# A change to a kernel

A Trainium2 kernel in raw Bass. Each change is traced through the code before it is run; then its result is given, and at the end why.

## The inputs

From the reference program:

~~~python
D_MODEL = 1024
BATCH = 1
SEQ = 512
DEPTH = 1
HEAD_DIM = 64
DSA_HEADS = 8
DIFF_HEADS = 4
DIFF_DIM = 64
IDX_HEADS = 8
IDX_DIM = 64
TOPK_MAX = 256
D_FF = 4 * D_MODEL
ROPE_THETA = 10000.0
EPS = 1e-6
Q_BLOCK = 128
NEG = -1e30
DSA_W = DSA_HEADS * HEAD_DIM
DIFF_W = DIFF_HEADS * 2 * DIFF_DIM
MIX_W = DSA_W + DIFF_W
IN_SIZES = (DSA_W, DSA_W, DSA_W,
            IDX_HEADS * IDX_DIM, IDX_DIM, IDX_HEADS,
            DIFF_W, DIFF_W, DIFF_W)
IN_COLS = int(sum(IN_SIZES))
SPLIT_POINTS = tuple(int(v) for v in np.cumsum(IN_SIZES)[:-1])
f32 = jnp.float32
N_HEADS_ATTN = 8
N_KV_HEADS = 2
HEAD_DIM_ATTN = 64
ATTN_GROUP = N_HEADS_ATTN // N_KV_HEADS
WINDOW = 128
ATTN_BLOCK = WINDOW
N_REL_BUCKETS = 32
REL_MAX_DISTANCE = 128
N_HEADS_MLSTM = 4
HEAD_DIM_MLSTM = 128
MLSTM_CHUNK = 64
CONV_WIDTH = 5
ATTN_Q_W = N_HEADS_ATTN * HEAD_DIM_ATTN
ATTN_KV_W = N_KV_HEADS * HEAD_DIM_ATTN
MLSTM_W = N_HEADS_MLSTM * HEAD_DIM_MLSTM
MLSTM_GATE_W = 2 * 2 * N_HEADS_MLSTM
def setup_inputs(seed=0):
    out = dict(first_inputs(seed))
    for name, value in second_inputs(seed + 1).items():
        if name != "x":
            out[name + "_2"] = value
    return out
def setup_inputs(seed=0):
    import zlib
    import numpy as np
    out = dict(_drawn_inputs(seed))
    spreads = {}
    factors = {'g_post_mix': 2.721,
     'g_pre_mlp': 2.857,
     'g_post_mlp': 2.903,
     'lambda_q1': 8.0,
     'norm1_g_2': 8.0,
     'attn_q_gain_2': 8.0,
     'attn_k_gain_2': 8.0,
     'attn_sink_2': 8.0,
     'rel_bias_table_2': 2.926,
     'mlstm_conv_b_2': 64.0,
     'mlstm_out_gain_2': 8.0,
     'merge_b_2': 8.0,
     'norm2_g_2': 4.714,
     'b_router_group_2': 5.27,
     'b_router_expert_2': 7.163}
    for name, (base, spread) in spreads.items():
        noise = np.random.default_rng([zlib.crc32(name.encode()), seed]).standard_normal(out[name].shape)
        drawn = base * np.exp(spread * noise) if base else spread * noise
        out[name] = __import__('jax').numpy.asarray(drawn.astype(out[name].dtype))
    for name, factor in factors.items():
        out[name] = (out[name] * factor).astype(out[name].dtype)
    return out
~~~

## The kernel

This version passes the check below. Parts that the changes do not touch are left out, as marked.

~~~python
import math
from contextlib import ExitStack
import numpy as np
import concourse.bass as bass
from concourse import mybir
F32 = mybir.dt.float32
I32 = mybir.dt.int32
ALU = mybir.AluOpType
ACT = mybir.ActivationFunctionType
AX = mybir.AxisListType
P = 128
D = 1024
SEQ = 512
NT = SEQ // P
KT = D // P
# ... lines 16 to 24 left out
LAM_INIT = 0.8 - 0.6 * math.exp(-0.3 * 0)
CONV = 5
DM = 128
MROWS = 36
NE, NG, EPG = 32, 4, 8
BLK = 64
NBLK = -(-SEQ // BLK)
N_SMALL = 15
MAXJOBS = 2 * SEQ // BLK
TURN = 5
ROUND = 1.5 * 2.0 ** 23
FIXED = 4
DOUBLE_AT = (6, 12, 18, 24)
DOUBLES = len(DOUBLE_AT)
STATIC = NE + DOUBLES
BLOCKS = STATIC + MAXJOBS + 2
def block_order():
    plain = iter(range(FIXED + DOUBLES, NE))
    order = []
    for q in range(NE):
        if q in DOUBLE_AT:
            t = DOUBLE_AT.index(q)
            order += [(q, FIXED + t), (q, NE + t)]
        else:
            order.append((q, q if q < FIXED else next(plain)))
# ... lines 50 to 62 stand in the diff
    order = list(dict.fromkeys(uses))
    order.remove(FIXED_DOWN)
    return order[:N_PLACES] + [FIXED_DOWN] + order[N_PLACES:]
LOADS = by_first_use(piece_uses())
GIVEN_UP = list(dict.fromkeys(reversed(piece_uses())))[::-1]
SPLIT = LOADS[N_PLACES:N_PLACES + 2]
PLACE = {m: m for m in LOADS[:N_PLACES]}
COUNT = {m: 1 for m in LOADS[:N_PLACES]}
FOLLOWS = {}
for at, m in enumerate(LOADS[N_PLACES:]):
    FOLLOWS[m] = GIVEN_UP[at]
    PLACE[m] = PLACE[FOLLOWS[m]]
    COUNT[m] = COUNT[FOLLOWS[m]] + (2 if m in SPLIT else 1)
QA, KA, VA, QI, KI, WI, QD, KD, VD = 0, 512, 1024, 1536, 2048, 2112, 2120, 2632, 3144
QA2, KVA2, QM, KM, VM, OM, GM, MG = 0, 512, 768, 1280, 1792, 2304, 2816, 2832
def build(nc, io, out):
    ctx = ExitStack()
    with ctx:
        def sb(name, shape, dt=F32):
            return ctx.enter_context(nc.sbuf_tensor(name, shape, dt))
        def sem(name):
            return ctx.enter_context(nc.semaphore(name))
        ps = ctx.enter_context(nc.psum_tensor("ps", [P, 8, 512], F32))
        W = sb("W", [P, 8 * 4096 + 8 * 516])
        ring = [W[:, s * 4096:(s + 1) * 4096] for s in range(2)]
# ... lines 88 to 253 left out
        r_gm, r_low, r_v1, r_v2, r_dv, r_x2 = (work(NT) for _ in range(6))
        r_gd, r_ge, r_eq4, r_hg = (work(NT, NG) for _ in range(4))
        r_e, r_e2, r_eq8, r_h1, r_h2 = (work(NT, EPG) for _ in range(5))
# ... lines 257 to 259 left out
        r_two, r_jobs, r_near, r_far = (work(NE) for _ in range(4))
        r_one, r_ord, r_neg, r_move = (work(NE - FIXED) for _ in range(4))
# ... lines 262 to 305 left out
        gb_load = sem("gb_load")
# ... lines 307 to 320 left out
        lam_dot, lam_exp = sem("lam_dot"), sem("lam_exp")
        score_done, masked, negmax = sem("score_done"), sem("masked"), sem("negmax")
        exp_done, prob_ready = sem("exp_done"), sem("prob_ready")
        probT_done, pt_ready, pv_done = sem("probT_done"), sem("pt_ready"), sem("pv_done")
        o_sq, o_ss, o_std, o_evac = sem("o_sq"), sem("o_ss"), sem("o_std"), sem("o_evac")
        y_done, x_ready = sem("y_done"), sem("x_ready")
        ysumsq, ystd = sem("ysumsq"), sem("ystd")
        gates_raw, gate_abs, gate_rows = sem("gates_raw"), sem("gate_abs"), sem("gate_rows")
        conv_in, conv_done, qk_ready = sem("conv_in"), sem("conv_done"), sem("qk_ready")
        vone_done = sem("vone_done")
        vext_done, va2_done, sig_done = sem("vext_done"), sem("va2_done"), sem("sig_done")
        sq_done, ssb_done, hstd_done, qkn_done, kdup_done = (
            sem("sq_done"), sem("ssb_done"), sem("hstd_done"), sem("qkn_done"), sem("kdup_done"))
        btab_done, bline_ready, bline_store, bias_load = (
            sem("btab_done"), sem("bline_ready"), sem("bline_store"), sem("bias_load"))
        onehot_load = sem("onehot_load")
        grow_done, grow_evac, scan_done, gcol_done, acol_ready, em_ready = (
            sem("grow_done"), sem("grow_evac"), sem("scan_done"), sem("gcol_done"), sem("acol_ready"),
            sem("em_ready"))
        mb_done, nmd_done, wexp_done, qk_done, sw_done, num_done, hsum_done = (
            sem("mb_done"), sem("nmd_done"), sem("wexp_done"), sem("qk_done"), sem("sw_done"),
            sem("num_done"), sem("hsum_done"))
        mnorm_done = sem("mnorm_done")
        gate_sig, u_done = sem("gate_sig"), sem("u_done")
        gate_prod, gate_kept, gate_read = sem("gate_prod"), sem("gate_kept"), sem("gate_read")
# ... lines 346 to 367 stand in the diff
        G1 += [("ki", 1, 0, kiT), ("rope", ASIDE, 0, qdT[:, 0, :])]
        G1 += [("wi", ASIDE, 0, None)]
        N_IDX_FROM = len(G1)
        G1 += [("rope", ASIDE, c, qdT[:, c, :]) for c in range(1, 4)]
        G1 += [("rope", 2, c, kdT[:, c, :]) for c in range(4)]
        G1 += [("val", 3, i, vd[:, i, :]) for i in range(NT)]
        BESIDE1 = len(G1)
        for chunk, dst in ((4, qaT), (5, kaT)):
            G1 += [("rope", chunk, c, dst[:, c, :]) for c in range(4)]
        G1 += [("val", 6, i, va[:, i, :]) for i in range(NT)]
        def bank1(g):
            return 4 + g % 4 if g < BESIDE1 else 4 + g % 2
        def count1(g, kinds):
            return sum(G1[n][0] in kinds for n in range(g + 1))
        def piece(a):
            return (BESIDE1 + a // 2, a % 2) if a < 24 else None
        def group_over(a):
            return piece(a)[0] if a >= 0 and piece(a) and piece(a)[1] else None
        b = C_P2
        G2 = [("vm", b, i) for i in range(NT)]
        C_GATES = b + 1
        G2 += [("knorm", b + 1, 0), ("va2", b + 1, 0), ("va2", b + 1, 1)]
        G2 += [("qnorm", b + 2, c) for c in range(4)]
        BESIDE = len(G2)
        G2 += [("conv", b + 3, c) for c in range(4)] + [("conv", b + 4, c) for c in range(4)]
# ... lines 393 to 446 left out
        for half in range(2):
# ... lines 448 to 477 left out
                return up_kept, c + 2
            return up_read, 7 * (c - 1) + READ_BY[PRODUCTS[p - 1]]
        GATE_READ = dict(P2=1, P6=2, P3=4, P7=5, P4=7)
        def gate_bank(n):
            return 5 if n < 14 else 4 + (n - 14) % 4
        DOWN_BANK = dict(P1=0, P2=1, P5=2, P6=3, P3=4, P7=5, P4=6)
        T_PRE, T_MIX, T_MLP, T_N1, T_BR, T_N2 = range(6)
        NORM = {T_PRE: 0, T_MLP: 1, T_N1: 2, T_N2: 3}
        def turn_bank(n, i, half):
            if n in (T_MIX, T_MLP):
                return 2 + half
            if n == T_PRE:
                return (2 * i + half) % 7
            if n == T_BR:
                return i
            return (2 * i + half) % 4
        TURNS1 = [(T_MIX, 0), (T_MIX, 1), (T_MIX, 2), (T_MLP, 0), (T_MIX, 3), (T_MLP, 1), (T_MLP, 2), (T_MLP, 3)]
        def turned_by(n, i):
            if n in (T_MIX, T_MLP):
                return 8 + sum(len(turned_halves(a)) for a, _ in TURNS1[:TURNS1.index((n, i)) + 1])
            return {T_PRE: 0, T_N1: 20, T_BR: 28, T_N2: 32}[n] + len(turned_halves(n)) * (i + 1)
        def turned_halves(n):
            return (1,) if n in (T_MIX, T_BR) else (0, 1)
        def out_bank(i):
# ... lines 502 to 508 stand in the diff
        def given_up(m):
            q, j = divmod(FOLLOWS[m], 3)
            return ex["down" if j == 2 else "gu"], last_of(q) + 1
        assert STATIC % 2 == 0
        block = ctx.enter_context(nc.Block())
        @block.sync
        def _(sp):
            for i in range(NT):
                sp.dma_start(x[:, i, :], io["x"][0, i * P:(i + 1) * P, :]).then_inc(x_load[i], 16)
            def load(c, src):
                if c >= 2:
                    sp.wait_ge(*chunk_done[c - 2])
                k, n = src.shape[1], src.shape[2]
                dst = kv_view(c) if c == C_GATES else ring_view(c, k, n)
                sp.dma_start(dst, src).then_inc(ring_load[c % 2], 16)
            def up_cols(at):
                return io["w_up"][0][:, at].rearrange("(k p) c -> p k c", p=P)
            for c in range(2):
                load(c, chunks[c])
            def bcast(src):
                return src.partition_broadcast(P)
            smalls = []
            def small_in(dst, src):
                smalls.append(dst)
# ... lines 533 to 578 left out
            for half in range(2):
# ... lines 580 to 584 left out
                wa = ring[c % 2][:, 0:2048].rearrange("p (k n) -> p k n", k=4)
                wm = ring[c % 2][:, 2048:4096].rearrange("p (k n) -> p k n", k=4)
                for kv, sm in enumerate((ring_load[c % 2], branch_load)):
                    sp.dma_start(wa[64 * kv:64 * kv + 64], io["w_branch_attn_2"][0][256 * kv:256 * kv + 256, cols]
# ... lines 589 to 600 left out
            fixed(6)
            sp.wait_ge(w_sums, 85)
            sp.wait_ge(y_done, 18 + 2 * WO.index("M5"))
            fixed(3)
            fixed(4)
            sp.wait_ge(t_sums, 45)
            sp.wait_ge(y_done, 18 + 2 * WO.index("M3"))
            fixed(7)
            sp.wait_ge(y_done, 18 + 2 * WO.index("M7"))
            fixed(5)
            for i in range(NT):
                sp.wait_ge(x_ready, WO_FINAL[i])
                sp.dma_start(out[0, i * P:(i + 1) * P, :], x[:, i, :]).then_inc(out_store, 16)
            sp.wait_ge(y_done, 18 + 2 * WO.index("M6"))
            fixed(8)
            sp.wait_ge(logits_done, 5)
            fixed(9)
            sp.wait_ge(row_scaled, NT)
            sp.wait_ge(out_store, 16 * NT)
            sp.wait_ge(first_cols, 2)
            fixed(10)
            def expert_at(q):
                at = next(b for r, b in ORDER if r == q) - FIXED
                return sp.value_load(placed[0:1, at:at + 1], min_val=0, max_val=NE - 1)
            def part_of(m, which, half):
# ... lines 626 to 632 stand in the diff
            part_of(SPLIT[1], which[FIXED], 0).then_inc(piece_load[PLACE[SPLIT[1]]], 16)
            sp.wait_ge(ex["gu"], 1)
            part_of(SPLIT[0], SPLIT[0] // 3, 1).then_inc(piece_load[PLACE[SPLIT[0]]], 16)
            part_of(SPLIT[1], which[FIXED], 1).then_inc(piece_load[PLACE[SPLIT[1]]], 16)
            for m in LOADS[N_PLACES + 2:]:
                q, j = divmod(m, 3)
                if q not in which:
                    which[q] = expert_at(q)
                sp.wait_ge(*given_up(m))
                if m not in HALVED:
                    sp.dma_start(weights(m), source[j][which[q]]).then_inc(piece_load[PLACE[m]], 16)
                elif j == 2:
                    for half in range(2):
                        part_of(m, which[q], half).then_inc(down_half[half], 16)
                elif j == 0:
# ... lines 648 to 659 stand in the diff
                        ks = slice(4 * half, 4 * half + 4)
                        for q in range(2):
                            sp.dma_start(again[q][:, ks, :], source[q][which][:, ks, :]).then_inc(ov[nm_], 16)
                    sp.wait_ge(ex["down"], j + STATIC)
                    sp.dma_start(again[2], source[2][which]).then_inc(ov["wd"], 16)
                sp.wait_ge(rows_out, n * 16 + 16 * STATIC)
                sp.sem_inc(fetches, 1)
            sp.wait_ge(rows_out, 16 * STATIC)
            sp.wait_ge(out_store, 16 * NT)
        @block.gpsimd
        def _(pool):
            step = [0]
            def then(ins):
                step[0] += 1
                ins.then_inc(zero_ready, 1)
                pool.wait_ge(zero_ready, step[0])
            pool.memset(epsc[:, :], EPS).then_inc(const_ready, 1)
            for t, v in ((ident, 0.0), (cmask, 0.0), (fmask, 0.0), (ones, 0.0)):
                then(pool.memset(t[:, :], v))
            then(pool.affine_select(out=ident[:, :], in_=ident[:, :], compare_op=ALU.not_equal, fill=1.0,
                                    base=0, pattern=[[-1, P]], channel_multiplier=1))
            then(pool.affine_select(out=cmask[:, 384:512], in_=cmask[:, 384:512], compare_op=ALU.is_ge, fill=NEG,
                                    base=0, pattern=[[-1, P]], channel_multiplier=1))
            then(pool.affine_select(out=fmask[:, :], in_=fmask[:, :], compare_op=ALU.is_ge, fill=NEG,
# ... lines 684 to 694 left out
            pool.dma_start(gb[:, :], io["g_post_mix"].partition_broadcast(P).rearrange("p o d -> p (o d)")).then_inc(gb_load, 16)
# ... lines 696 to 698 left out
            pool.dma_start(gb[:, :], io["g_post_mlp"].partition_broadcast(P).rearrange("p o d -> p (o d)")).then_inc(gb_load, 16)
# ... lines 700 to 714 left out
                if c in (1, 2):
                    pool.wait_ge(gate_prod, 7 * c - 1)
                pool.tensor_tensor(s1_, a21, a22, ALU.add).then_inc(w_sums, 1)
                pool.wait_ge(w_sums, 64 + 4 * c + 1)
                pool.tensor_tensor(s2_, s1_, a11, ALU.subtract).then_inc(w_sums, 1)
                pool.wait_ge(w_sums, 64 + 4 * c + 2)
                pool.tensor_tensor(s4_, a12, s2_, ALU.subtract).then_inc(w_sums, 1)
                pool.wait_ge(gate_prod, 7 * c + 3)
                pool.tensor_tensor(s1_, a11, a21, ALU.subtract).then_inc(w_sums, 1)
                pool.wait_ge(w_sums, 64 + 4 * c + 4)
            b11, b12, b21, b22 = (hT[:, 4 * k:4 * k + 4, 256 * t:256 * t + 256] for k in range(2) for t in range(2))
            pool.wait_ge(pv_done, N_UNITS1 + NT)
            pool.wait_ge(scan_done, 1)
            gate_h_sum(0, b12, b11)
            gate_h_sum(1, b22, gate_h[0])
            gate_h_sum(2, b22, b12)
            gate_h_sum(3, gate_h[1], b21)
            for c in range(3):
                gate_w_sums(c)
            pool.wait_ge(num_done, 8)
            pool.wait_ge(wexp_done, 56)
            gate_w_sums(3)
            pool.wait_ge(hsum_done, 8)
            pool.wait_ge(gate_prod, 20)
# ... lines 739 to 745 stand in the diff
            pool.wait_ge(ring_load[C_WO2 % 2], 16 * (C_WO2 // 2 + 1))
            out_sum("M4", wo_b(1, 0), wo_b(0, 0), ALU.subtract)
            pool.wait_ge(u_done, 8)
            then(pool.memset(allone[:, :], 1.0))
            then(pool.memset(ltri[:, :], 0.0))
            pool.affine_select(out=ltri[:, :], in_=ltri[:, :], compare_op=ALU.is_ge, fill=1.0,
                               base=0, pattern=[[-1, P]], channel_multiplier=1).then_inc(masks_ready, 1)
            nall = NG + NE
# ... lines 754 to 760 stand in the diff
            out_sum("M3", wo_b(0, 1), wo_b(1, 1), ALU.subtract)
            out_sum("M7", wo_b(1, 0), wo_b(1, 1), ALU.add)
            out_sum("M1", wo_b(0, 0), wo_b(1, 1), ALU.add)
            out_sum("M6", wo_b(0, 0), wo_b(0, 1), ALU.add)
            pool.wait_ge(ids_ready, 1)
            for s in range(2):
                pool.wait_ge(h_store[s], 16 * (NT // 2))
            def gather_tokens(s):
                pool.sem_inc(fetches, 1)
                pool.indirect_dma_start(out=xs[0:BLK, s, :], out_offset=None, in_=h_dram,
                                        in_offset=bass.IndirectOffsetOnAxis(ap=idcol[:, s:s + 1], axis=0),
                                        bounds_check=SEQ - 1, oob_is_err=False).then_inc(gather[s], 16)
            nth = [0]
            def index_column(col_, b):
                nth[0] += 1
                pool.tensor_copy(idcol[:, col_:col_ + 1], row_ids[:, b:b + 1]).then_inc(idcol_ready, 1)
                pool.wait_ge(idcol_ready, nth[0])
            def block_at(n):
                return ORDER[n][1] if n < STATIC else n
            def fetch(n, s, turned):
                if turned > 0:
                    pool.wait_ge(ex["xt"], turned)
                index_column(s, block_at(n))
                gather_tokens(s)
            def add_rows(s):
                pool.sem_inc(fetches, 1)
                pool.indirect_dma_start(out=out[0], out_offset=bass.IndirectOffsetOnAxis(ap=idcol[:, 2 + s:3 + s], axis=0),
                                        in_=ys[0:BLK, s, :], in_offset=None, bounds_check=SEQ - 1, oob_is_err=False,
                                        compute_op=ALU.add).then_inc(rows_out, 16)
            def spread(n):
                last = n == STATIC - 1
# ... lines 792 to 798 stand in the diff
                    index_column(2 + n % 2, block_at(n))
                if n:
                    pool.wait_ge(rows_out, 16 * n)
                add_rows(n % 2)
            for n in range(2, 5):
# ... lines 804 to 809 stand in the diff
            base = nth[0]
            pool.wait_ge(job_ready, 1)
            n = pool.value_load(njobs[0:1, 0:1], min_val=0, max_val=MAXJOBS)
            with pool.If(n > 0):
                with pool.Fori(0, n) as j:
                    pool.wait_ge(ex["xt"], j + STATIC)
                    pool.tensor_copy(idcol[:, 0:1], row_ids[:, bass.ds(j + (STATIC + 2), 1)]).then_inc(idcol_ready, 1)
                    pool.wait_ge(idcol_ready, j * 2 + (base + 1))
                    gather_tokens(0)
                    pool.wait_ge(ex["ys"], j + (STATIC + 1))
                    pool.tensor_copy(idcol[:, 2:3], row_ids[:, bass.ds(j + STATIC, 1)]).then_inc(idcol_ready, 1)
                    pool.wait_ge(idcol_ready, j * 2 + (base + 2))
                    pool.wait_ge(rows_out, j * 16 + 16 * STATIC)
                    add_rows(0)
        @block.tensor
        def _(pe):
            free_when = {}
            def take(*banks):
                for b in banks:
                    if b in free_when:
                        pe.wait_ge(*free_when.pop(b))
            pe.wait_ge(const_ready, 2)
            turns = [0]
            def turn(n, tiles=range(NT)):
                for i in tiles:
# ... lines 835 to 871 left out
            def dense1(g, parts):
                kind, c, j, _ = G1[g]
# ... lines 874 to 938 left out
            def scores(step):
                for un in step:
                    for c, (q, k, _) in enumerate(un["maps"]):
# ... lines 942 to 1201 left out
            def window_pairs():
                def scores(p):
                    if p < 4:
                        pe.wait_ge(qkn_done, 2 + p)
                    for un in PAIRS[p]:
                        m = un["m"]
                        q, k, _ = un["maps"][0]
# ... lines 1209 to 1353 left out
            pe.wait_ge(wr_scaled, 1)
# ... lines 1355 to 1383 left out
            for _ in range(9):
                pe.matmul(ps[:, 6, :], ident[:, :], cmask[:, :], start=True, stop=True)
            pe.wait_ge(masks_ready, 1)
# ... lines 1387 to 1423 left out
            def gate_up(s, w, ks=range(KT)):
                for k in ks:
                    for part in range(2):
                        ins = pe.matmul(ps[64 * part:64 * part + 64, 2, :], xsT[s][:, k, :], w[part][:, k, :],
                                        start=(k == 0), stop=(k == KT - 1))
                if KT - 1 in ks:
                    ins.then_inc(ex["gu"], 1)
                return ins
# ... lines 1432 to 1436 left out
            def down(w, arrived=None):
                for k in range(4):
                    if arrived is not None and k % 2 == 0:
                        pe.wait_ge(arrived[k // 2], 16)
                    for half in range(2):
                        ins = pe.matmul(ps[64 * half:64 * half + 64, 4, :], hidT[:, k, :],
                                        w[:, k, half * 512:(half + 1) * 512], start=(k == 0), stop=(k == 3))
                ins.then_inc(ex["down"], 1)
            def turn_rows(n):
                pe.wait_ge(ex["hid"], n + 1)
                turn_hidden()
            def block_down(n):
                q, _ = ORDER[n]
                pe.wait_ge(ex["hT"], n + 1)
                if n:
                    pe.wait_ge(ex["ys"], n)
                if 3 * q + 2 in HALVED:
                    down(weights(3 * q + 2), down_half)
                else:
                    pe.wait_ge(*loaded(3 * q + 2))
                    down(weights(3 * q + 2))
            for n, (q, _) in enumerate(ORDER):
                s = n % 2
                pe.wait_ge(ex["xT"], n + 1)
                w = [weights(3 * q), weights(3 * q + 1)]
                if 3 * q not in HALVED:
# ... lines 1463 to 1485 stand in the diff
            pe.wait_ge(job_ready, 1)
            n = pe.value_load(njobs[0:1, 0:1], min_val=0, max_val=MAXJOBS)
            with pe.If(n > 0):
# ... lines 1489 to 1495 stand in the diff
                    turn_tokens(0)
                    turn_rows(j + STATIC)
                    pe.wait_ge(ex["hT"], j + (STATIC + 1))
                    pe.wait_ge(ov["wd"], j * 16 + 16)
                    pe.wait_ge(last_rows, 1)
                    pe.wait_ge(ex["ys"], j + STATIC)
                    down(again[2])
        @block.scalar
        def _(act):
            steps = [0]
            def then(ins):
                steps[0] += 1
                ins.then_inc(ac, 1)
                act.wait_ge(ac, steps[0])
            def sumsq(tmp, src, out_col, done, n_done):
                act.activation(tmp, src, ACT.Square, accum_out=out_col).then_inc(done, 1)
                act.wait_ge(done, n_done)
            def norm(n, i):
                q = 4 * NORM[n] + i
                if n == T_PRE:
                    act.wait_ge(x_load[i], 32 if i == 1 else 16)
                else:
                    act.wait_ge(x_ready, WO_FINAL[i] if n == T_N2 else {T_MLP: 0, T_N1: 4}[n] + i + 1)
                sumsq(scratch if n == T_MLP else ptb[:, :, :], x[:, i, :].rearrange("p (a b) -> p a b", a=2), ss[:, q:q + 1], sumsq_done, q + 1)
# ... lines 1520 to 1554 left out
            def dense1(g):
                kind, _, _, dst = G1[g]
# ... lines 1557 to 1659 left out
            def dense(n):
                nonlocal qn
                kind, _, c = G2[n]
# ... lines 1663 to 1771 left out
            for r in range(8):
                if r < 7:
                    weights_out(r + 1)
                for _ in range(1 + r % 2):
# ... lines 1776 to 1843 left out
            scale_row(3)
            keep_row(3)
            act.wait_ge(idT_done, 1)
            act.activation(first_scale[0:64, 0:1], ps[0:64, 3, 2:3], ACT.Copy)
            act.activation(first_scale[64:128, 0:1], ps[0:64, 3, 0:1], ACT.Copy)
            act.activation(first_scale[0:64, 1:2], ps[64:128, 3, 2:3], ACT.Copy)
            act.activation(first_scale[64:128, 1:2], ps[64:128, 3, 1:2], ACT.Copy).then_inc(first_w, 1)
            act.wait_ge(ex["xT"], 1)
            for k in range(KT):
                ins = act.activation(xsT[1][:, k, :], ps[:, k // 4, (k % 4) * P + BLK:(k % 4 + 1) * P], ACT.Copy,
                                     scale=gcol[:, 6, k:k + 1])
            ins.then_inc(ex["xT"], 1)
            then(act.activation(std[:, 0:1], epsc[:, 0:1], ACT.Silu))
            act.wait_ge(first_w, 1)
            act.wait_ge(slots_ready, 1)
            def hidden_silu(n, scale=None):
                act.wait_ge(ex["gu"], n)
                if scale is None:
                    act.activation(sgate, ps[0:64, 2, :], ACT.Silu).then_inc(ex["silu"], 1)
                else:
                    act.activation(sgate, ps[0:64, 2, :], ACT.Silu, scale=scale).then_inc(ex["silu"], 1)
            def rows(n, s, shared=False):
                act.wait_ge(ex["down"], n)
                ins = act.activation(ys[0:64, s, 0:512], ps[0:64, 4, :], ACT.Copy)
                if not shared:
# ... lines 1869 to 1880 stand in the diff
                with act.Fori(0, n) as j:
                    hidden_silu(j + (STATIC + 1))
                    act.wait_ge(rows_out, j * 16 + 16 * STATIC)
                    rows(j + (STATIC + 1), 0)
        @block.vector
        def _(dve):
            steps = [0]
            def then(ins):
                steps[0] += 1
                ins.then_inc(dv, 1)
                dve.wait_ge(dv, steps[0])
            def bc(col_, n):
                return col_.unsqueeze(len(col_.shape)).broadcast_to(list(col_.shape) + [n])
            turned = [0]
            def take_turned(n, i, halves=None, taken=1):
                for half in halves or turned_halves(n):
                    g = turned[0]
                    turned[0] += 1
                    dve.wait_ge(turn_done, g + 1)
                    src = ps[:, turn_bank(n, i, half), :].rearrange("p (k t) -> p k t", k=4)
                    dst = (yT if n == T_BR else hT)[:, 4 * half:4 * half + 4, i * P:(i + 1) * P]
                    if n == T_BR:
                        then(dve.tensor_tensor(dst, src, bc(gcol[:, 4, 4:8], P), ALU.mult))
                        dve.tensor_tensor(dst, dst, sigT[:, :, i * P:(i + 1) * P], ALU.mult).then_inc(turn_evac, 1)
                    else:
# ... lines 1906 to 1976 left out
            def dense1(g):
                kind, _, _, dst = G1[g]
# ... lines 1979 to 1992 left out
            for g in range(BESIDE1):
# ... lines 1994 to 2017 left out
                if g >= N_IDX_FROM + 2:
                    for _ in range(4 if G1[g][0] == "val" else 2 if g == 9 else 3):
# ... lines 2020 to 2036 left out
            def scores(step):
                for un in step:
                    w = un["w"]
                    for c, (_, _, mask) in enumerate(un["maps"]):
# ... lines 2041 to 2073 left out
            for a in range(N_STEPS + 3):
# ... lines 2075 to 2092 left out
                if a == 28:
                    dve.wait_ge(gb_load, 16)
# ... lines 2095 to 2163 left out
            for _ in weight_sums_up(0):
# ... lines 2165 to 2183 left out
            for c in range(8):
# ... lines 2185 to 2222 left out
                for _ in following:
                    pass
            for n in range(8):
# ... lines 2226 to 2245 left out
                if n == 7:
                    dve.wait_ge(gb_load, 32)
# ... lines 2248 to 2287 left out
            def dense(n):
                nonlocal qn
                kind, _, c = G2[n]
# ... lines 2291 to 2450 left out
            for r in range(8):
# ... lines 2452 to 2456 left out
                for _ in range(1 + r % 2):
# ... lines 2458 to 2570 left out
            dve.wait_ge(masks_ready, 1)
# ... lines 2572 to 2641 left out
                dve.wait_ge(idT_done, 2)
                dve.tensor_copy(slot_weight, ps[0:BLK, 7, BLOCKS:2 * BLOCKS])
                token_ids(row_ids, ps[0:BLK, 7, 0:BLOCKS], id_work).then_inc(ids_ready, 1)
            def turned_tokens(s, n):
                dve.wait_ge(ex["xt"], n)
                for half in range(2):
                    ins = dve.tensor_tensor(xsT[s][:, 4 * half:4 * half + 4, :],
                                            ps[:, half, 0:4 * 96].rearrange("p (k t) -> p k t", k=4)[:, :, 0:BLK],
                                            bc(row_gain[:, 4 * half:4 * half + 4], BLK), ALU.mult)
                ins.then_inc(ex["xT"], 1)
            def hidden(e, weight):
                dve.wait_ge(ex["silu"], e + 1)
                dve.wait_ge(ex["gu"], e + 1)
                dve.scalar_tensor_tensor(out=hid.rearrange("r (k p) -> r p k", k=4), in0=sgate.rearrange("r (p k) -> r p k", k=4),
                                         scalar=weight, in1=ps[64:128, 2, :].rearrange("r (p k) -> r p k", k=4),
                                         op0=ALU.mult, op1=ALU.mult).then_inc(ex["hid"], 1)
            def turned_hidden(n):
                dve.wait_ge(ex["ht"], n)
                dve.tensor_copy(hidT, ps[:, 6, 0:256].rearrange("p (k t) -> p k t", k=4)).then_inc(ex["hT"], 1)
            def place_choice(c):
                four = slice(NT * c, NT * (c + 1))
                at = block_tok[:, four, :]
                then(dve.tensor_tensor(at, bc(r_blk[:, four], BLOCKS), iot[:, 0:BLOCKS].unsqueeze(1).broadcast_to([P, NT, BLOCKS]),
                                       ALU.is_equal))
                then(dve.tensor_tensor(block_weight[:, four, :], at, bc(wpos[:, c, :], BLOCKS), ALU.mult))
# ... lines 2667 to 2673 stand in the diff
                if n:
                    turned_tokens(1 - n % 2, n)
                turned_hidden(n + 1)
                if n == 0:
                    place_choice(1)
                    all_rows()
            dve.wait_ge(ex["down"], STATIC)
            dve.wait_ge(rows_out, 16 * (STATIC - 2))
            dve.tensor_copy(ys[0:64, (STATIC - 1) % 2, 512:1024], ps[64:128, 4, :]).then_inc(last_rows, 1)
            n = dve.value_load(njobs[0:1, 0:1], min_val=0, max_val=MAXJOBS)
            with dve.If(n > 0):
                with dve.Fori(0, n) as j:
                    hidden(j + STATIC, slot_weight[:, bass.ds(j + STATIC, 1)])
                    turned_tokens(0, j + STATIC)
                    turned_hidden(j + (STATIC + 1))
_INS = ["x", "w_in", "w_out", "w_up", "w_down", "g_pre_mix", "g_post_mix", "g_pre_mlp", "g_post_mlp",
        "g_diff_sub", "lambda_q1", "lambda_k1", "lambda_q2", "lambda_k2", "norm1_g_2", "w_in_2",
        "attn_q_gain_2", "attn_k_gain_2", "attn_sink_2", "rel_bias_table_2", "mlstm_conv_w_2",
        "mlstm_conv_b_2", "mlstm_gate_b_2", "mlstm_out_gain_2", "w_branch_attn_2", "w_branch_mlstm_2",
        "merge_b_2", "w_out_2", "norm2_g_2", "w_router_group_2", "b_router_group_2",
        "w_router_expert_2", "b_router_expert_2", "w_expert_gate_2", "w_expert_up_2", "w_expert_down_2"]
def shape_constants():
    inv = (1.0 / (np.float32(10000.0) ** (np.arange(0, HD, 2, dtype=np.float32) / np.float32(HD)))).astype(np.float32)
    ang = (np.arange(SEQ, dtype=np.float32)[None, :] * inv[:, None]).astype(np.float32)
    cos, sin = np.cos(ang), np.sin(ang)
# ... lines 2699 to 2721 left out
~~~

## The check

Each version is built for the chip and then run in the instruction-level simulator with its race detector on. The run must end, and the outputs must be finite and agree with the reference within bounds. A version can fail by a data race, a semaphore race, a deadlock, NaN or inf, wrong values, a read of memory that it has not written, or a refusal by the build. The simulator fills memory that was never written with NaN and refuses most reads of bytes that still belong to an earlier tile.

## Change 1, to the kernel above

~~~diff
--- before.py
+++ after.py
@@ -50,13 +50,16 @@
     return order
 ORDER = block_order()
 N_PLACES = 11
-HALVED = (3 * NE - 3, 3 * NE - 2, 3 * NE - 1)
+REUSED = NE - 2
+EARLY = NE - 3
+HALVED = (3 * REUSED, 3 * REUSED + 1, 3 * NE - 3, 3 * NE - 2, 3 * NE - 1)
 FIXED_DOWN = 3 * FIXED - 1
 def piece_uses():
     experts = [q for q, _ in ORDER]
     uses = [(0, 1), (2,), (3 * experts[1], 3 * experts[1] + 1)]
     for q, behind in zip(experts[2:], experts[1:]):
-        uses += [(3 * q, 3 * q + 1), (3 * behind + 2,)]
+        gate_up, down = (3 * q, 3 * q + 1), (3 * behind + 2,)
+        uses += [down, gate_up] if behind == EARLY else [gate_up, down]
     uses.append((3 * experts[-1] + 2,))
     return [m for use in uses for m in use]
 def by_first_use(uses):
@@ -346,22 +349,22 @@
         logits_done, r_exp, route_act = sem("logits_done"), sem("r_exp"), sem("route_act")
         h_store = [sem(f"h_store{s}") for s in range(2)]
         sel_ready, rank_done, slots_ready = sem("sel_ready"), sem("rank_done"), sem("slots_ready")
-        wr_load, wr_scaled, masks_ready = sem("wr_load"), sem("wr_scaled"), sem("masks_ready")
+        wr_scaled, masks_ready = sem("wr_scaled"), sem("masks_ready")
         last_taken, first_ready, first_cols, first_w = sem("last_taken"), sem("first_ready"), sem("first_cols"), sem("first_w")
         root_ready, row_scaled = sem("root_ready"), sem("row_scaled")
         table_cols, table_rows = sem("table_cols"), sem("table_rows")
         fetches = sem("fetches")
         idT_done, ids_ready, job_ready = sem("idT_done"), sem("ids_ready"), sem("job_ready")
         piece_load = [sem(f"piece_load{p}") for p in range(N_PLACES)]
-        first_half = sem("first_half")
         gather = [sem(f"gather{s}") for s in range(2)]
         rows_out, last_rows = sem("rows_out"), sem("last_rows")
-        gu_half = [sem(f"gu_half{h}") for h in range(2)]
+        gu_half = [[sem(f"gu_half{q}_{h}") for h in range(2)] for q in (REUSED, NE - 1)]
         down_half = [sem(f"down_half{h}") for h in range(2)]
         idcol_ready = sem("idcol_ready")
         EXPERT = ("xt", "xT", "gu", "silu", "hid", "ht", "hT", "down", "ys")
         ex = {n: sem(f"ex_{n}") for n in EXPERT}
-        ov = {n: sem(f"over_{n}") for n in ("wa", "wb", "wd", "half_free")}
+        ov = {n: sem(f"over_{n}") for n in ("wa", "wb", "wd")}
+        half_free = sem("half_free")
         out_store = sem("out_store")
         ASIDE = -1
         G1 = [("rope", 0, c, qiT[:, c, :]) for c in range(4)]
@@ -502,7 +505,6 @@
             return 0 if i == 2 else 4
         def last_of(q):
             return max(n for n, (r, _) in enumerate(ORDER) if r == q)
-        REUSED = NE - 2
         again = [weights(3 * REUSED + j) for j in range(3)]
         def loaded(m):
             return piece_load[PLACE[m]], 16 * COUNT[m]
@@ -626,7 +628,7 @@
                 k = weights(m).shape[1] // 2
                 ks = slice(k * half, k * (half + 1))
                 return sp.dma_start(weights(m)[:, ks, :], source[m % 3][which][:, ks, :])
-            sp.wait_ge(first_half, 1)
+            sp.wait_ge(half_free, 1)
             part_of(SPLIT[0], SPLIT[0] // 3, 0).then_inc(piece_load[PLACE[SPLIT[0]]], 16)
             sp.wait_ge(job_ready, 1)
             which = {FIXED: expert_at(FIXED)}
@@ -648,12 +650,12 @@
                     sp.wait_ge(*given_up(m + 1))
                     for half in range(2):
                         for g in range(2):
-                            part_of(m + g, which[q], half).then_inc(gu_half[half], 16)
+                            part_of(m + g, which[q], half).then_inc(gu_half[q - REUSED][half], 16)
             n = sp.value_load(njobs[0:1, 0:1], min_val=0, max_val=MAXJOBS)
             with sp.If(n > 0):
                 with sp.Fori(0, n) as j:
                     which = sp.value_load(jobs[0:1, bass.ds(j, 1)], min_val=0, max_val=NE - 1)
-                    sp.wait_ge(ov["half_free"], j + 1)
+                    sp.wait_ge(half_free, j + 2)
                     for half, nm_ in enumerate(("wa", "wb")):
                         if half:
                             sp.wait_ge(ex["gu"], j + STATIC)
@@ -739,7 +741,7 @@
             pool.dma_start(row_gain, io["norm2_g_2"][0].rearrange("(p k) -> p k", k=KT)).then_inc(gb_load, 16)
             for dst, name in ((wr[:, :, 0:NG], "w_router_group_2"), (wr[:, :, NG:NG + NE], "w_router_expert_2")):
                 pool.dma_start(dst, io[name][0].rearrange("(k p) e -> p k e", p=P), allow_slow_non_contiguous=True
-                               ).then_inc(wr_load, 16)
+                               ).then_inc(gb_load, 16)
             def out_sum(name, a, b, op):
                 pool.tensor_tensor(wo_bsum[name], a, b, op).then_inc(w_sums, 1)
             pool.wait_ge(u_done, 1)
@@ -754,7 +756,7 @@
             rows_ = slice(0, 64 + nall)
             pool.tensor_tensor(halves_sum, ident[rows_, 0:nall], ident[rows_, 64:64 + nall], ALU.add)
             pool.memset(wr[:, :, nall:], 0.0)
-            pool.wait_ge(wr_load, 32)
+            pool.wait_ge(gb_load, 80)
             pool.tensor_tensor(wr[:, :, 0:nall], wr[:, :, 0:nall], gcol[:, 6, :].unsqueeze(2).broadcast_to([P, KT, nall]), ALU.mult
                                ).then_inc(wr_scaled, 1)
             pool.wait_ge(ring_load[(C_WO2 + 1) % 2], 16 * ((C_WO2 + 1) // 2 + 1))
@@ -792,7 +794,6 @@
                 if last:
                     pool.wait_ge(rows_out, 16 * (n - 1))
                     index_column(2 + n % 2, block_at(n))
-                    fetch(STATIC + 1, 0, STATIC - 1)
                     pool.wait_ge(last_rows, 1)
                 pool.wait_ge(ex["ys"], n + 1)
                 if not last:
@@ -804,6 +805,8 @@
                 fetch(n, n % 2, n - 3)
             pool.wait_ge(out_store, 16 * NT)
             for n in range(STATIC):
+                if n == STATIC - 2:
+                    fetch(STATIC + 1, 0, STATIC - 1)
                 spread(n)
                 if n + 5 <= STATIC:
                     fetch(n + 5, (n + 5) % 2, n + 2)
@@ -1463,23 +1466,23 @@
                     pe.wait_ge(*loaded(3 * q))
                     pe.wait_ge(*loaded(3 * q + 1))
                 else:
-                    pe.wait_ge(gu_half[0], 32)
+                    pe.wait_ge(gu_half[q - REUSED][0], 32)
                 half_done = gate_up(s, w, range(4))
                 if n == 0:
-                    half_done.then_inc(first_half, 1)
+                    half_done.then_inc(half_free, 1)
                     turn_tables()
                 if n == last_of(REUSED):
-                    half_done.then_inc(ov["half_free"], 1)
+                    half_done.then_inc(half_free, 1)
                 if 3 * q in HALVED:
-                    pe.wait_ge(gu_half[1], 32)
+                    pe.wait_ge(gu_half[q - REUSED][1], 32)
                 gate_up(s, w, range(4, KT))
                 if n:
                     pe.wait_ge(gather[1 - s], 16 * ((n + 1) // 2))
                     turn_tokens(1 - s)
-                if n > 1:
+                if n > 1 and ORDER[n - 1][0] != EARLY:
                     block_down(n - 1)
                 turn_rows(n)
-                if n == 0 or n == STATIC - 1:
+                if n == 0 or n == STATIC - 1 or q == EARLY:
                     block_down(n)
                 if n == 0:
                     all_slots()
@@ -1489,7 +1492,7 @@
                 with pe.Fori(0, n) as j:
                     pe.wait_ge(ex["xT"], j + (STATIC + 1))
                     pe.wait_ge(ov["wa"], j * 32 + 32)
-                    gate_up(0, again, range(4)).then_inc(ov["half_free"], 1)
+                    gate_up(0, again, range(4)).then_inc(half_free, 1)
                     pe.wait_ge(ov["wb"], j * 32 + 32)
                     gate_up(0, again, range(4, KT))
                     pe.wait_ge(gather[0], j * 16 + (8 * STATIC + 16))
@@ -1869,12 +1872,15 @@
                     ins = act.activation(ys[0:64, s, 512:1024], ps[64:128, 4, :], ACT.Copy)
                 ins.then_inc(ex["ys"], 1)
             for n in range(STATIC + 1):
-                if n < STATIC:
+                early = n and ORDER[n - 1][0] == EARLY
+                if n < STATIC and not early:
                     hidden_silu(n + 1, first_scale[0:64, n:n + 1] if n < 2 else None)
                 if n:
                     if n > 2:
                         act.wait_ge(rows_out, 16 * (n - 2))
                     rows(n, (n - 1) % 2, n == STATIC)
+                if early:
+                    hidden_silu(n + 1)
             act.wait_ge(job_ready, 1)
             n = act.value_load(njobs[0:1, 0:1], min_val=0, max_val=MAXJOBS)
             with act.If(n > 0):
@@ -2667,7 +2673,7 @@
                 dve.tensor_tensor(at, at, bc(tokid[:, c, :], BLOCKS), ALU.mult)
                 dve.tensor_tensor(place_hot[:, four, :], bc(r_slot[:, four], BLK),
                                   iot[:, 0:BLK].unsqueeze(1).broadcast_to([P, NT, BLK]), ALU.is_equal).then_inc(slots_ready, 1)
-            dve.wait_ge(gb_load, 48)
+            dve.wait_ge(gb_load, 80)
             place_choice(0)
             for n, (_, b) in enumerate(ORDER):
                 hidden(n, first_scale[64:128, n:n + 1] if n < 2 else slot_weight[:, b:b + 1])
~~~

### Trace

**Step 1, the hunks in order.**
- Module level: `REUSED`=30 and `EARLY`=29 are new names. `HALVED` gains pieces 90 and 91. `piece_uses` puts down 89 before 90, 91.
- Semaphores: `wr_load` and `first_half` go, `gu_half` becomes 2x2, `half_free` leaves `ov`.
- The local `REUSED` goes.
- sync: `first_half` becomes `half_free` 1, half loads use `gu_half[q - REUSED]`, and the overflow wait is `half_free` j+2.
- gpsimd: both `wr` DMAs increment `gb_load`, and the wait becomes 80.
- gpsimd: `fetch(37, 0, 35)` moves from the last spread to before `spread(34)`. It touches idcol column 0, xs slot 0 and gather[0].
- tensor: new half waits. Down of block 33 moves into step 33 (banks 4 and 6, hidT).
- scalar: at n=34 `rows` precedes `hidden_silu`.
- vector: `gb_load` 48 becomes 80.

**Step 2, positions.** `block_order` doubles 6, 12, 18 and 24, so ORDER has 36 entries. Expert 28 is at n=32, 29 at n=33, 30 at n=34, 31 at n=35. EARLY is not doubled. The assignment `gate_up, down = (3 * q, 3 * q + 1), (3 * behind + 2,)` is two tuples. `behind == EARLY` holds only for q=30.

**Step 3, does a later piece count on a load of 90 or 91 that no longer increments `piece_load`?** `COUNT` still adds one for them. The tail by last use is 81,82,80,84,85,83,87,88,86,89,90,91,93,94,92,95. Of 96 pieces, the first 85 are given up, so the last one followed is 85. Nothing follows 90 or 91, and no wait reads their `COUNT`. The followers are 86→78, 89→79, 90→77, 91→81, 93→82, 94→80, 92→84, 95→85. Pieces 89, 92 and 86 follow pieces loaded through `piece_load`, so their counts hold. The first 11 loads and `SPLIT` come before the changed part.

**Step 4, sync's waits at the tail.** For 89: gu ≥ last_of(26)+1 = 31. For 90 and 91, before the four half DMAs: `ex["down"]` ≥ 30 and `ex["gu"]` ≥ 32. m=91 has j=1 and issues nothing. For 93/94: gu ≥ 32 and down ≥ 31. For 92 and 95: gu ≥ 33. PE reaches gu 33 at step 32, before it wants 90 at step 34, so no cycle arises. Loads are issued as 89, then 90/91, matching use.

**Step 5, can one expert's halves satisfy another's wait?** q=30 uses `gu_half[0]`, q=31 uses `gu_half[1]`. Each semaphore takes exactly two increments of 16 and is waited at 32. With one shared pair a wait at 32 could have been ambiguous; the split excludes that. PE waits half 0 before k 0..3 and half 1 before k 4..7. Piece 92 is not halved and `block_down(34)` uses `loaded(92)`.

**Step 6, `half_free`.** Only PE increments it: 1 at n=0, 2 at n=34, then one per job. Sync waits 1, then j+2: for j=0, 2; for j=1, 3. Value 2 comes from the last matmul of k 0..3 of expert 30, and the Trainium skill (the TensorE page) says matmuls complete in program order. So the wa overwrite of k 0..3 follows its readers. The wb overwrite waits gu ≥ 36, wd waits down ≥ 36. `again` names 90, 91, 92, and none of their places is loaded again afterwards.

**Step 7, PE steps 33 to 35.** Step 33: gate_up, turn tokens, `block_down(32)` (ys ≥ 32), `turn_rows(33)`, then `block_down(33)` waiting hT ≥ 34 and ys ≥ 33. Step 34: ORDER[33] is EARLY, no down; `turn_rows(34)`. Step 35: `block_down(34)` waiting ys ≥ 34, `turn_rows(35)`, `block_down(35)`. Each down occurs once, in order.
Is bank 6 free at `turn_rows(34)`? `block_down(33)` already waited hT 34, the copy out of it. Is hidT overwritten under down 33? DVE's `turned_hidden(35)` waits ht 35, whose PE instruction stands behind down 33. Bank 4 for down 33 is freed by ys 33.

**Step 8, ACT against that order.** Iteration 33: `hidden_silu(34)` on gu 34, then `rows(33)` on down 33, giving ys 33, which down 33 needs. Iteration 34: `rows(34)` waits rows_out 16*32 and down 34, then `hidden_silu(35)` on gu 35. Down 34 does not depend on silu 35. rows_out 512 comes from `spread(31)`, whose ys 32 is older. Iteration 35: silu 36, then rows(35). Iteration 36: early is false, so no silu 37. sgate: gu 35 comes after PE waited hid 34, so the former reader is finished. Bank 2 likewise. Slot 1 of ys for block 33 is guarded by rows_out 512.

**Step 9, does the earlier fetch block the pool?** Pool at n=34 has issued spreads 0..33 and waits xt ≥ 35, which is PE step 35's `turn_tokens`. PE needs gate_up(35), hid 35, silu 35 and, before that, ACT `rows(34)` with rows_out 512. None needs `spread(34)`. `rows(35)` needs 528 and `rows(36)` 544, from spreads 32 and 33, both issued before the fetch. DVE's last copy wants 16*34 = 544 too. No cycle.

**Step 10, the fetch's memory.** Slot-0 fetches are 2, 4, ..., 36: 18 of them, 288. Block 36 is turned at step 35, making xt 35, exactly the wait. That turn waited gather[0] ≥ 288, so both xs slot 0 and idcol column 0 are released, and gather 37 cannot satisfy the 288 wait. The overflow loop waits 304. The number of `index_column` calls is unchanged, so `base` holds. Column 37 lies inside BLOCKS=54.

**Step 11, `gb_load`.** The increments printed are post_mix 16, post_mlp 32, row_gain 48, wr 64 and 80. Intermediate values are ambiguous with three DMAs in flight, but both later waits are at the full 80. Could DVE's wait at 32 be met by a wr DMA? These are issued after pool waited num_done 8, hsum_done 8 and gate_prod 20, second-half work behind the n == 7 wait. row_gain stood there already. The lines producing those counts are left out, as is any further wait on 48 or on `wr_load`; nothing printed has one.

**Step 12, names and counts.** Two semaphores go and two come, so the number is unchanged. No buffer grows. `q` in the sync loop comes from `divmod(m, 3)`, and the index is 0 or 1. Every removed name has its printed waits replaced.

**Step 13, weighing.** No fault is met in the printed lines. The riskiest new access is down 33 at step 33 beside the ACT reordering, closed by `pe.wait_ge(ex["ys"], n)`. Next is the moved gather into xs slot 0, closed by xt ≥ 35. The remaining doubt lies in left-out users of `gb_load`. The forecast is that the version passes.

Verdict before the run: it passes the check (chance of passing: 89 in 100).

### Result

The version passed the check. It also gave the right result on a Trainium2 chip.

## Why change 1 passed

A near version failed with a semaphore race:

~~~text
SemaphoreRace: PE (I-6614) waits for semaphore $237 gu_half0 >= 32, which can be met by SP (I-711) (incremented it to 16), SP (I-712) (incremented it to 32) and also by SP (I-735) (incremented it to 48), SP (I-736) (incremented it to 64): on hardware the wait may pass after either.
~~~

From that version to this one (the hunks that bear on the fault; 6 others are left out):

~~~diff
--- before.py
+++ after.py
@@ -357,13 +357,13 @@
         idT_done, ids_ready, job_ready = sem("idT_done"), sem("ids_ready"), sem("job_ready")
         piece_load = [sem(f"piece_load{p}") for p in range(N_PLACES)]
-        first_half = sem("first_half")
         gather = [sem(f"gather{s}") for s in range(2)]
         rows_out, last_rows = sem("rows_out"), sem("last_rows")
-        gu_half = [sem(f"gu_half{h}") for h in range(2)]
+        gu_half = [[sem(f"gu_half{q}_{h}") for h in range(2)] for q in (REUSED, NE - 1)]
         down_half = [sem(f"down_half{h}") for h in range(2)]
         idcol_ready = sem("idcol_ready")
         EXPERT = ("xt", "xT", "gu", "silu", "hid", "ht", "hT", "down", "ys")
         ex = {n: sem(f"ex_{n}") for n in EXPERT}
-        ov = {n: sem(f"over_{n}") for n in ("wa", "wb", "wd", "half_free")}
+        ov = {n: sem(f"over_{n}") for n in ("wa", "wb", "wd")}
+        half_free = sem("half_free")
         out_store = sem("out_store")
         ASIDE = -1
@@ -651,10 +651,10 @@
                     for half in range(2):
                         for g in range(2):
-                            part_of(m + g, which[q], half).then_inc(gu_half[half], 16)
+                            part_of(m + g, which[q], half).then_inc(gu_half[q - REUSED][half], 16)
             n = sp.value_load(njobs[0:1, 0:1], min_val=0, max_val=MAXJOBS)
             with sp.If(n > 0):
                 with sp.Fori(0, n) as j:
                     which = sp.value_load(jobs[0:1, bass.ds(j, 1)], min_val=0, max_val=NE - 1)
-                    sp.wait_ge(ov["half_free"], j + 1)
+                    sp.wait_ge(half_free, j + 2)
                     for half, nm_ in enumerate(("wa", "wb")):
                         if half:
@@ -1467,13 +1467,13 @@
                     pe.wait_ge(*loaded(3 * q + 1))
                 else:
-                    pe.wait_ge(gu_half[0], 32 * (q - REUSED + 1))
+                    pe.wait_ge(gu_half[q - REUSED][0], 32)
                 half_done = gate_up(s, w, range(4))
                 if n == 0:
-                    half_done.then_inc(first_half, 1)
+                    half_done.then_inc(half_free, 1)
                     turn_tables()
                 if n == last_of(REUSED):
-                    half_done.then_inc(ov["half_free"], 1)
+                    half_done.then_inc(half_free, 1)
                 if 3 * q in HALVED:
-                    pe.wait_ge(gu_half[1], 32 * (q - REUSED + 1))
+                    pe.wait_ge(gu_half[q - REUSED][1], 32)
                 gate_up(s, w, range(4, KT))
                 if n:
~~~

The easiest place to break was the pair of half-load counts. `HALVED` now covers experts 30 and 31, and SP issues the loads of 93 and 94 after only `given_up(93)` (gu 32) and `given_up(94)` (down 31). PE's first wait for expert 30 stands at n=34. Nothing makes SP wait for that or for expert 30's loads to land, so loads of both experts can be in flight together.

The near version used one semaphore per half: `part_of(m + g, which[q], half).then_inc(gu_half[half], 16)`, waited at `32 * (q - REUSED + 1)`. The message names PE I-6614 waiting for `gu_half0 >= 32`. SP I-711 and I-712 bring it to 32, and I-735 and I-736 go on to 64. By the code these are likely the half-0 loads of expert 30 and then of 31. The deciding rule comes from the message, and the DMA page agrees: engines finish independently, so when DMAs in flight share a semaphore, a later one's early increments can fill the count.

This version has `gu_half[q - REUSED][half]`, waited at 32. Each semaphore receives exactly two increments of 16, so 32 is the full total and can be reached only with both loads landed. On a chip the near version could read weights that have not landed; that was not run.

The other counts stay sound: `half_free` is raised by PE alone, and both printed late waits on `gb_load` are at its full 80.

The trace in hindsight. Step 5 decided it: it names the shared pair as ambiguous at 32 and closes it by the split, exactly the near version's fault. Steps 3 and 4 recount correctly: 93 follows 82 and 94 follows 80, giving gu 32 and down 31. Steps 7 to 10 also hold: 18 gathers make 288, and the overflow wait is 304.



Step 11 rested partly on left-out lines for the DVE wait at 32 and for other users of `wr_load` or `gb_load`. The pass settles these doubts for the simulated run.

To carry over. When a second group of DMA loads starts to use a semaphore that an earlier group also raises, check whether the issuer waits for the first group's consumer or for the first group's loads to land. If it does neither, an intermediate count is ambiguous, and unless every wait takes the joint total of both groups, as the late waits on `gb_load` do at 80, each group needs its own semaphore waited at its full total.
